# A change to a kernel

A Trainium2 kernel in raw Bass. Each change is traced through the code before it is run; then its result is given, and at the end why.

## The inputs

From the reference program:

~~~python
D_MODEL = 1024
BATCH = 1
SEQ = 256
DEPTH = 2
ATTN_WIDTH = D_MODEL // 2
RNN_WIDTH = D_MODEL - ATTN_WIDTH
DIFF_HEAD_DIM = 64
N_DIFF_HEADS = ATTN_WIDTH // (2 * DIFF_HEAD_DIM)
V_HEAD_DIM = 2 * DIFF_HEAD_DIM
ROT_DIM = DIFF_HEAD_DIM // 4
ROPE_THETA = 500000.0
LRU_BLOCK = 64
N_LRU_BLOCKS = RNN_WIDTH // LRU_BLOCK
CONV_WIDTH = 4
LRU_C = 8.0
D_FF = 4 * D_MODEL
PLE_DIM = 256
Q_BLOCK = 128
EPS = 1e-6
IN_WIDTH = 3 * ATTN_WIDTH + 2 * RNN_WIDTH
DEPTH_2 = 4
N_MIXERS = 3
N_A = (DEPTH_2 + 2) // 3
N_B = (DEPTH_2 + 1) // 3
N_C = DEPTH_2 // 3
N_HEADS = 16
HEAD_DIM = D_MODEL // N_HEADS
D_FF_2 = ((8 * D_MODEL // 3 + 127) // 128) * 128
ROT_DIM_2 = HEAD_DIM // 4
NEG = -1e30
MOBA_BLOCK = 256
MOBA_TOPK = 3
MOBA_Q_CHUNK = 32
MLA_Q_RANK = 384
MLA_KV_RANK = 256
MLA_NOPE = 64
MLA_ROPE = 32
MLA_V = 64
MLA_IN = MLA_Q_RANK + MLA_KV_RANK + MLA_ROPE
_drawn_inputs = setup_inputs
def setup_inputs(seed=0):
    out = dict(first_inputs(seed))
    for name, value in second_inputs(seed + 1).items():
        if name != "x":
            out[name + "_2"] = value
    return out
def setup_inputs(seed=0):
    import zlib
    import numpy as np
    out = dict(_drawn_inputs(seed))
    spreads = {}
    factors = {'lam_q': 3.231,
     'b_gate_a': 8.0,
     'b_gate_x': 8.0,
     'g_ple': 6.744,
     'norm_ffn1_2': 4.065,
     'norm_ffn2_2': 4.866,
     'mla_q_norm_2': 8.0,
     'mla_kv_norm_2': 8.0,
     'final_norm_2': 2.783}
    for name, (base, spread) in spreads.items():
        noise = np.random.default_rng([zlib.crc32(name.encode()), seed]).standard_normal(out[name].shape)
        drawn = base * np.exp(spread * noise) if base else spread * noise
        out[name] = __import__('jax').numpy.asarray(drawn.astype(out[name].dtype))
    for name, factor in factors.items():
        out[name] = (out[name] * factor).astype(out[name].dtype)
    return out
~~~

## The kernel

This version passes the check below. Parts that the changes do not touch are left out, as marked.

~~~python
import math
from contextlib import ExitStack
import numpy as np
import concourse.bass as bass
from concourse import mybir
P = 128
SEQ, D = 256, 1024
TT = SEQ // P
KT = D // P
CH = 2048
RAW, SPLIT = 6, 3
HALF = CH // 2
DEPTH_A, DEPTH_B = 2, 4
# ... lines 14 to 17 left out
HEADS, HD = 16, 64
MLA_QR, MLA_KVR, MLA_ROPE = 384, 256, 32
MLA_HD = HD + MLA_ROPE
MLA_IN = MLA_QR + MLA_KVR + MLA_ROPE
Q_BLOCKS = CH // P
# ... lines 23 to 27 left out
CHUNKS_MIX_A, CHUNKS_PLE = 14, 5
CHUNKS_MLP, CHUNKS_FFN = 2 * PAIRS_A, 3 * PAIRS_B
CHUNKS_MIX_B = {"stick": 16, "moba": 16, "mla": 12}
N_CHUNKS = (DEPTH_A * (CHUNKS_MIX_A + CHUNKS_MLP + CHUNKS_PLE)
            + DEPTH_B * 2 * CHUNKS_FFN + sum(CHUNKS_MIX_B[m] for m in MIXERS))
assert N_CHUNKS % RAW == 0
# ... lines 34 to 40 stand in the diff
    def __init__(self, known, take):
        self.known, self.take = known, take
        self.sems, self.count, self.marks = {}, {}, {}
    def sem(self, name):
# ... lines 45 to 48 left out
    def sig(self, name, key, by=1):
        sem = self.sem(name)
        self.count[name] += by
        assert (name, key) not in self.marks, (name, key)
        self.marks[name, key] = self.count[name]
        return sem, by
    def when(self, name, key):
        return self.sem(name), 1 if self.known is None else self.known[name, key]
# ... lines 57 to 69 left out
def write(nc, known, stream, x, pT, positions, gains, gains_T, lam_qk, lru_cols, gates, consts, out):
    f32, f32r, bf16 = mybir.dt.float32, mybir.dt.float32r, mybir.dt.bfloat16
    ALU, ACT, AX = mybir.AluOpType, mybir.ActivationFunctionType, mybir.AxisListType
    PHASES = phases()
    ctx = ExitStack()
    with ctx:
        def sb(name, shape, dt=f32):
            return ctx.enter_context(nc.sbuf_tensor(name, shape, dt))
        S = Signals(known, lambda name: ctx.enter_context(nc.semaphore(name)))
        sig, when = S.sig, S.when
        raw = sb("raw", [P, RAW, CH])
        w_hi = sb("w_hi", [P, SPLIT, CH], f32r)
        w_lo = sb("w_lo", [P, SPLIT, CH], f32r)
# ... lines 83 to 88 left out
        gain_T = sb("gain_T", [P, N_NORMS + 1, KT])
        rb_diag = sb("rb_diag", [P, 2 * SEQ])
        rb, diag = rb_diag[:, 0:SEQ], rb_diag[:, SEQ:2 * SEQ]
        cst = sb("cst", [P, C_END])
        ropeA = sb("ropeA", [P, 2, SEQ])
        small = sb("small", [P, 256])
        lru_par = sb("lru_par", [P, DEPTH_A, L_END])
        bfc = sb("bfc", [P, 3, P], bf16)
        tri_r = sb("tri_r", [P, P], f32r)
        keep_hi = sb("keep_hi", [P, 2, CAUSAL], f32r)
        acc = ctx.enter_context(nc.psum_tensor("acc", [P, 4, 512], f32))
        tb = ctx.enter_context(nc.psum_tensor("tb", [P, 4, 512], f32))
        ident, rot, fold = cst[:, C_ID:C_ID + P], cst[:, C_ROT:C_ROT + P], cst[:, C_FOLD:C_FOLD + P]
        tri, every, strict = cst[:, C_TRI:C_TRI + P], cst[:, C_ALL:C_ALL + P], cst[:, C_STRICT:C_STRICT + P]
        ident_b, causal_b, strict_b = bfc[:, 0, :], bfc[:, 1, :], bfc[:, 2, :]
        def cut(at, *shape):
            n = int(np.prod(shape))
            v = big[:, at:at + n]
            if len(shape) == 2:
                return v.rearrange("p (a b) -> p a b", a=shape[0])
            if len(shape) == 3:
                return v.rearrange("p (a b c) -> p a b c", a=shape[0], b=shape[1])
            return v
# ... lines 112 to 117 left out
        a_gr, a_xc, a_r, a_i, a_a, a_th = [cut(3072 + 1024 * i, 4, SEQ) for i in range(6)]
        a_x = cut(9216, 4, SEQ + 3)
# ... lines 120 to 137 left out
        lam = small[:, 144:146]
        sp8, sp8n = small[:, 146:154], small[:, 154:162]
        t8a, t8b = small[:, 162:170], small[:, 170:178]
# ... lines 141 to 144 left out
        dots = small[:, 228:232]
        dexp = small[:, 232:236]
        def split_hi(act, c, j=0, i=0):
            k = c + j
            if isinstance(i, int) and k + RAW * i >= N_CHUNKS:
                return
            act.wait_ge(raw_full[k % RAW], 16 * (k // RAW + 1) + 16 * i)
            if k >= SPLIT:
                act.wait_ge(chunk_used, k - SPLIT + 1 + RAW * i)
            act.activation(w_hi[:, k % SPLIT, :], raw[:, k % RAW, :], ACT.Copy).then_inc(hi_done, 1)
        def split_lo(dve, c, j=0, i=0):
            k = c + j
            if isinstance(i, int) and k + RAW * i >= N_CHUNKS:
                return
            dve.wait_ge(hi_done, k + 1 + RAW * i)
            dve.tensor_tensor(w_lo[:, k % SPLIT, :], raw[:, k % RAW, :], w_hi[:, k % SPLIT, :],
                              ALU.subtract).then_inc(lo_done, 1)
        QUARTERS = [slice(0, HALF // 2), slice(HALF // 2, HALF), slice(HALF, CH)]
        def part_hi(act, j):
            act.wait_ge(*(when("half_in", 0) if j < 2 else (raw_full[0], 16)))
            p = QUARTERS[j]
            act.activation(w_hi[:, 0, p], raw[:, 0, p], ACT.Copy).then_inc(*(sig("part_hi", j) if j < 2 else (hi_done, 1)))
        def part_lo(dve, j):
            dve.wait_ge(*(when("part_hi", j) if j < 2 else (hi_done, 1)))
# ... lines 169 to 174 stand in the diff
            pool.tensor_tensor(w_lo[:, k % SPLIT, :], raw[:, k % RAW, :], w_hi[:, k % SPLIT, :],
                               ALU.subtract).then_inc(lo_done, 1)
        def used(eng, k, i=0):
            eng.wait_ge(chunk_used, k + 1 + RAW * i)
        def columns_by_steps(pe, c, dst, tiles, kts, width, i=0, src=None, m=P, after=None):
# ... lines 180 to 185 stand in the diff
            order = [(f, kt) for f in range(tiles) for kt in range(kts)]
            if after is not None:
                order.sort(key=lambda step: step[1])
            for f, kt in order:
                at = kt * width + f * m
                hi, lo = w_hi[:, s, at:at + m], w_lo[:, s, at:at + m]
                if after is not None and f == 0:
                    after(kt)
                pe.matmul(dst(f), hi, src[:, kt, 0, :], start=kt == 0 and (after is None or f == 0), stop=False,
                          skip_group_check=after is not None)
                pe.matmul(dst(f), hi, src[:, kt, 1, :], start=False, stop=False, skip_group_check=after is not None)
                last = pe.matmul(dst(f), lo, src[:, kt, 0, :], start=False, stop=kt == kts - 1,
                                 skip_group_check=after is not None)
# ... lines 199 to 204 left out
        def rows(pe, c, dst, src, kts, n, start, stop, i=0, view=None, acc_done=None, after=None, before_last=None,
                 between=None, by_tile=False):
            pe.wait_ge(lo_done, c + 1 + RAW * i)
# ... lines 208 to 264 left out
        def x_high(act, n, b):
            act.wait_ge(*when("transposed", (n, b)))
            for kt in (2 * b, 2 * b + 1):
                last = act.activation(xT[:, kt, 0, :], tb[:, b, (kt % 2) * SEQ:(kt % 2 + 1) * SEQ], ACT.Copy,
                                      scale=gain_T[:, n, kt:kt + 1])
# ... lines 270 to 273 left out
        def factor_act(act, n, kind):
# ... lines 275 to 279 left out
            if n == BRIDGE + 1:
                for t in range(TT):
                    act.wait_ge(*when("gained", t))
                    act.activation(cut(4096 + D * (2 + t), D), xn[:, t, :], ACT.Square,
                                   accum_out=ss2[:, t:t + 1]).then_inc(*sig("sumsq", (BRIDGE, t)))
                act.wait_ge(*when("meansq", BRIDGE))
                act.activation(rms, ms, ACT.Sqrt).then_inc(*sig("root", BRIDGE))
# ... lines 287 to 291 left out
        def spread_act(act, n, kind):
            if kind not in ("mlp", "ple", "end"):
                act.wait_ge(*when("spread", n))
                act.activation(rb, acc[:, 3, 0:SEQ] if kind == "ffn" else tb[:, 3, 0:SEQ], ACT.Copy).then_inc(*sig("rb", n))
        def spread(pe, n, to=tb[:, 3, 0:SEQ]):
            pe.wait_ge(*when("diag", n))
            pe.matmul(to, every, diag, start=True, stop=True).then_inc(*sig("spread", n))
        def newton(dve, root, mean, a, b, out_, key):
# ... lines 300 to 302 left out
            dve.tensor_tensor(b, a, a, ALU.mult).then_inc(*sig("own", (key, "sq")))
            dve.wait_ge(*when("own", (key, "sq")))
            dve.tensor_tensor(b, b, mean, ALU.mult).then_inc(*sig("own", (key, "xm")))
            dve.wait_ge(*when("own", (key, "xm")))
            dve.tensor_scalar(b, b, -0.5, 1.5, ALU.mult, ALU.add).then_inc(*sig("own", (key, "nt")))
            dve.wait_ge(*when("own", (key, "nt")))
            dve.tensor_tensor(out_, b, a, ALU.mult).then_inc(*sig("own", (key, "rstd")))
# ... lines 310 to 325 left out
                dve.tensor_tensor(r2, first_rstd, first_rstd, ALU.mult).then_inc(*sig("own", "bridge0"))
# ... lines 327 to 329 left out
                dve.tensor_tensor(ss2, ss2, r2, ALU.mult).then_inc(*sig("own", "bridge1"))
# ... lines 331 to 333 left out
                dve.tensor_tensor(rstd, rstd, first_rstd, ALU.mult).then_inc(*sig("own", "bridge2"))
# ... lines 335 to 341 left out
                dve.tensor_tensor(row_scale, rstd, rstd, ALU.mult).then_inc(*sig("own", (n, "scale")))
                dve.wait_ge(*when("own", (n, "scale")))
            if kind == "ffn":
                dve.tensor_scalar(row_scale, rstd, 0.5, None, ALU.mult).then_inc(*sig("own", (n, "scale")))
# ... lines 346 to 354 left out
        def by_rb(dve, dst, src, n, first, factor=None):
# ... lines 356 to 361 left out
        def x_ready(pe, n):
            def after(kt):
# ... lines 364 to 376 left out
        def residual(dve, n, c_last, scale=None):
# ... lines 378 to 388 left out
        def repeat(eng, turns, last_phase, body, at=0):
# ... lines 390 to 599 left out
        def end_dve(dve, n, c_last):
            dve.wait_ge(*when("gain_in", END))
            def add(t, nn):
# ... lines 603 to 630 left out
        def end_act(act):
            def square(t, nn):
                h_ready(act, END, t, nn)
                part = slice(nn * 512, (nn + 1) * 512)
# ... lines 635 to 646 left out
            for t in range(TT):
                act.wait_ge(*when("end_rstd", t))
                act.wait_ge(*when("end_gained", (t, 1 - t)))
                part = slice(0, D) if t == 0 else slice(0, 512)
                act.activation(xn[:, t, part], xn[:, t, part], ACT.Copy, scale=e_rstd[:, t:t + 1])\
                   .then_inc(*sig("normed", (t, 1)))
        def end_pool(pool):
            pool.wait_ge(*when("gain_in", END))
            for t in range(TT):
                for nn in range(2 - t):
                    part = slice(nn * 512, (nn + 1) * 512)
# ... lines 658 to 676 left out
        def ple_act(act, l, c, n):
# ... lines 678 to 683 left out
            for nn in range(2):
                for t in range(TT):
# ... lines 686 to 689 left out
                    act.activation(xn[:, t, nn * 512:(nn + 1) * 512], acc[:, 2 * t + nn, :], ACT.Sigmoid,
                                   scale=rstd[:, t:t + 1]).then_inc(*sig("gate", (l, t, nn)))
# ... lines 692 to 706 left out
                    dve.tensor_tensor(g, tb[:, 2 * nn + t, :], g, ALU.mult).then_inc(*sig("own", ("ple", l, t, nn)))
# ... lines 708 to 760 left out
        def out_dve(dve, n, c):
            def add(t, nn):
# ... lines 763 to 777 left out
        def plan(turned, per_step, ahead):
# ... lines 779 to 785 left out
            steps = []
# ... lines 787 to 791 left out
        PLAN = {"moba": plan(True, 24, 6), "stick": plan(False, 22, 6)}
# ... lines 793 to 802 left out
        class Feed:
# ... lines 804 to 821 left out
            def product(self, e, u, after=None):
                pe, i = self.pe, self.i
                if u == 0:
                    if e >= 3:
                        fed_taken(pe, self.kind, i, e - 3 if e < 5 else e - 2)
                    if e % 3 == 2:
                        self.at = self.v_by_steps(e)
                    else:
                        o = fed_bank(e)
                        self.at = columns_by_steps(pe, self.c + e, lambda f: o[:, f * SEQ:(f + 1) * SEQ],
                                                   2, KT, SEQ, after=after)
                next(self.at, None)
                if u == UNITS - 1:
                    next(self.at, None)
# ... lines 836 to 883 left out
            dve.tensor_tensor(ropeA[:, 1, :], rb, cst[:, C_SINM:C_SINM + SEQ], ALU.mult).then_inc(*sig("own", ("tables", "b", i)))
# ... lines 885 to 890 left out
            dve.tensor_tensor(r, r, sin, ALU.mult).then_inc(*sig("own", ("turn", i, e)))
            dve.wait_ge(*when("own", ("turn", i, e)))
            dve.tensor_tensor(b, b, r, ALU.add).then_inc(*sig("turned", (i, e)))
        def v_take(act, i, c, e):
            used(act, c + e)
            g = e // 3
            for t in range(TT):
                last = act.activation(b_v[:, t, g * SEQ:(g + 1) * SEQ], fed_bank(e)[:, t * SEQ:(t + 1) * SEQ], ACT.Copy,
                                      scale=rstd[:, t:t + 1])
# ... lines 900 to 985 left out
        def softmax_act(act, i, scale, p_T, joined, behind, behind_cat=None):
            for p in range(N_PAIRS + 1):
# ... lines 988 to 998 left out
                if p < N_PAIRS:
                    act.wait_ge(*when("top", (i, p)))
                    for u in range(2):
# ... lines 1002 to 1004 left out
                        last = act.activation(dst[:, P:CAUSAL], tb[:, u, P:CAUSAL], ACT.Exp, bias=nmx[:, hd, 1:2],
                                              scale=scale, accum_out=sm[:, hd, 1:2])
# ... lines 1007 to 1019 left out
                    dve.tensor_reduce(mx[:, pair, 1], tb[:, 0:2, P:CAUSAL], AX.X, ALU.max).then_inc(*sig("own", ("mx", i, p)))
# ... lines 1021 to 1047 left out
        def moba_act(act, i, c, n):
            qkv_act(act, "moba", i, c, n)
            steps = PLAN["moba"][1]
# ... lines 1051 to 1053 left out
        def moba_dve(dve, i, c, n):
            qkv_dve(dve, "moba", i, c, n)
            steps = PLAN["moba"][1]
# ... lines 1057 to 1106 left out
        def stick_act(act, i, c, n):
            qkv_act(act, "stick", i, c, n)
            steps = PLAN["stick"][1]
# ... lines 1110 to 1138 left out
        def stick_dve(dve, i, c, n):
            qkv_dve(dve, "stick", i, c, n)
            steps = PLAN["stick"][1]
# ... lines 1142 to 1150 left out
                    dve.scalar_tensor_tensor(L, z_banks(p), 0.0, e, ALU.max, ALU.add).then_inc(*sig("own", ("l", i, p)))
# ... lines 1152 to 1186 left out
        for k_, unit in enumerate(LAT_UNITS):
# ... lines 1188 to 1350 left out
        def mla_act(act, i, c, n):
# ... lines 1352 to 1367 left out
            for j in range(2):
                act.activation(kv_T[:, j, 0, :], kv_s[:, j * SEQ:(j + 1) * SEQ], ACT.Copy,
                               scale=gain_T[:, N_NORMS, j:j + 1]).then_inc(*sig("kv_hi", (i, j)))
# ... lines 1371 to 1384 left out
        def mla_dve(dve, i, c, n):
            rstd2 = s8[0][:, 0:2]
            def stats(k):
# ... lines 1388 to 1390 left out
                dve.tensor_tensor(raw_ss, tb[:, k, 0:2], rstd2, ALU.mult).then_inc(*sig("own", ("lat_ss", i, k)))
                dve.wait_ge(*when("own", ("lat_ss", i, k)))
                dve.tensor_scalar(s8[1][:, two_], raw_ss, -1.0 / LAT_W[k], EPS, ALU.mult, ALU.add).then_inc(*sig("lat_ms", (i, k)))
                newton(dve, s8[2][:, two_], s8[1][:, two_], s8[3][:, two_], s8[4][:, two_], s8[5][:, two_], ("mla", i, k))
                dve.tensor_tensor(rk, s8[5][:, two_], rstd, ALU.mult).then_inc(*sig("own", ("lat_rk", i, k)))
# ... lines 1396 to 1403 left out
            dve.tensor_tensor(rstd2, rstd, rstd, ALU.mult).then_inc(*sig("own", ("rstd2", i)))
# ... lines 1405 to 1416 left out
            for j in range(2):
                dve.wait_ge(*when("kv_hi", (i, j)))
                dve.scalar_tensor_tensor(kv_T[:, j, 1, :], kv_s[:, j * SEQ:(j + 1) * SEQ], gain_T[:, N_NORMS, j:j + 1],
                                         kv_T[:, j, 0, :], ALU.mult, ALU.subtract).then_inc(*sig("kv_lo", (i, j)))
# ... lines 1421 to 1441 left out
        X0, X1, G0, Q0, K0, G1, Q1, K1, V0, V1, Y0, Y1, O0, O1 = range(CHUNKS_MIX_A)
# ... lines 1443 to 1456 left out
        def mix_a_pe(pe, l, c, n):
            def product(j, between={}, after=None):
                o = A_BANK[j]
                for u, _ in enumerate(columns_by_steps(pe, c + j, lambda f: o[:, f * SEQ:(f + 1) * SEQ], 2, KT, SEQ, after=after)):
                    if u in between:
                        between[u]()
# ... lines 1463 to 1497 left out
            def flip_heads(g):
                pe.wait_ge(*when("o_normed", (l, g)))
                for j in range(2):
                    for t in range(TT):
                        last = pe.transpose(tb[:, g, j * SEQ + t * P:j * SEQ + (t + 1) * P],
                                            a_o[:, t, (2 * g + j) * P:(2 * g + j + 1) * P], ident)
                last.then_inc(*sig("o_T", (l, g)))
            def out_rows(j, between={}, **kw):
# ... lines 1506 to 1518 stand in the diff
            for g in range(8):
                last = pe.matmul(r_bank(g) if g < 4 else i_bank(g - 4), a_bd[:, g, :], a_xc[:, g % 4, :], start=True, stop=True)
                if g == 3:
# ... lines 1522 to 1524 left out
            product(G1)
            pe.wait_ge(*when("gate_sig", l))
            if l == 0:
                pe.wait_ge(*when("masks", 0))
# ... lines 1529 to 1531 left out
            product(Q1)
            pe.wait_ge(*when("exps", ("a", l, 0)))
            scores(1)
            pe.wait_ge(*when("a_taken", (l, G0)))
            turn_weights(0)
            pe.wait_ge(*when("a_taken", (l, G1)))
# ... lines 1538 to 1561 left out
        def mix_a_act(act, l, c, n):
            par = lru_par[:, l, :]
            def raw_copy(j):
                used(act, c + j)
                act.activation(a_dst(j), two(A_BANK[j]), ACT.Copy).then_inc(*sig("a_raw", (l, j)))
            def exps(hd):
# ... lines 1568 to 1570 left out
                for u in range(2):
# ... lines 1572 to 1574 left out
                    last = act.activation(dst[:, P:CAUSAL], tb[:, u, P:CAUSAL], ACT.Exp, bias=nmx[:, m, 1:2],
                                          scale=HD ** -0.5, accum_out=sm[:, m, 1:2])
                last.then_inc(*sig("exps", ("a", l, hd)))
            def flip_copy(hd):
# ... lines 1579 to 1581 left out
                act.activation(att_T[:, 0:CAUSAL], tb[:, 2, 0:CAUSAL], ACT.Copy).then_inc(*sig("flip_out", ("a", l, hd)))
            def values(j):
                used(act, c + j)
                g = j - V0
                for t in range(TT):
                    last = act.activation(a_v[:, t, g * SEQ:(g + 1) * SEQ], A_BANK[j][:, t * SEQ:(t + 1) * SEQ], ACT.Copy,
                                          scale=rstd[:, t:t + 1])
# ... lines 1589 to 1596 left out
                act.wait_ge(*when("o_ms", (l, g)))
                act.activation(s8[1][:, 4 * g:4 * g + 4], s8[0][:, 4 * g:4 * g + 4], ACT.Sqrt)\
                   .then_inc(*sig("root", ("a", l, g)))
            def cat_high(g):
# ... lines 1601 to 1612 stand in the diff
            raw_copy(K0)
            split_hi(act, c, K0 + SPLIT)
            act.wait_ge(*when("gates", (l, 0)))
            for t in range(4):
                act.activation(a_r[:, t, :], r_bank(t), ACT.Sigmoid,
                               bias=par[:, L_BA + t:L_BA + t + 1]).then_inc(*sig("own_act", ("r", l, t)))
            act.wait_ge(*when("gates", (l, 1)))
            for t in range(4):
                last = act.activation(a_i[:, t, :], i_bank(t), ACT.Sigmoid, bias=par[:, L_BX + t:L_BX + t + 1])
            last.then_inc(*sig("gate_sig", l))
            act.wait_ge(*when("own_act", ("r", l, 3)))
            act.wait_ge(*when("factors", 0))
            for t in range(4):
                act.activation(a_a[:, t, :], a_r[:, t, :], ACT.Exp, scale=sp8n[:, 4 * l + t:4 * l + t + 1])
                last = act.activation(a_th[:, t, :], a_r[:, t, :], ACT.Tanh, scale=sp8[:, 4 * l + t:4 * l + t + 1])
# ... lines 1628 to 1635 left out
            act.wait_ge(*when("a_taken", (l, G0)))
            act.wait_ge(*when("a_taken", (l, G1)))
# ... lines 1638 to 1647 left out
            for g in range(2):
                act.wait_ge(*when("lru_y", (l, g)))
                act.activation(cat[:, 4 + 2 * g:6 + 2 * g, 0, :], a_gr[:, 2 * g:2 * g + 2, :], ACT.Copy).then_inc(*sig("y_hi", (l, g)))
# ... lines 1651 to 1663 left out
            split_hi(act, c, Y1 + SPLIT)
            cat_high(1)
            split_hi(act, c, O0 + SPLIT)
        def mix_a_dve(dve, l, c, n):
            par = lru_par[:, l, :]
            def take(j):
                used(dve, c + j)
                by_rb(dve, a_dst(j), two(A_BANK[j]), n, j == X0).then_inc(*sig("a_taken", (l, j)))
            def turn(j):
                b, bank = a_dst(j), two(A_BANK[j])
                dve.wait_ge(*when("rotated", ("a", l, j)))
                dve.tensor_tensor(bank, bank, rb_sin.unsqueeze(1).to_broadcast([P, 2, SEQ]), ALU.mult)
                dve.tensor_tensor(b, b, rb_cos.unsqueeze(1).to_broadcast([P, 2, SEQ]),
                                  ALU.mult).then_inc(*sig("own", ("turn", "a", l, j)))
# ... lines 1678 to 1692 stand in the diff
                dve.wait_ge(*when("scores", ("a", l, hd)))
                dve.tensor_reduce(mx[:, pair, 0], tb[:, 0:2, 0:P], AX.X, ALU.max)
                dve.tensor_reduce(mx[:, pair, 1], tb[:, 0:2, P:CAUSAL], AX.X, ALU.max).then_inc(*sig("own", ("mx", "a", l, hd)))
                dve.wait_ge(*when("own", ("mx", "a", l, hd)))
                dve.tensor_scalar(nmx[:, pair, :], mx[:, pair, :], -(HD ** -0.5), None, ALU.mult).then_inc(*sig("top", ("a", l, hd)))
            def weights(hd):
# ... lines 1699 to 1702 left out
                dve.scalar_tensor_tensor(cf, sm[:, 2 * hd, :], lam[:, l:l + 1], rs[:, 2 * hd + 1, :], ALU.mult,
                                         ALU.mult).then_inc(*sig("own", ("cf", l, hd)))
                dve.wait_ge(*when("own", ("cf", l, hd)))
                dve.scalar_tensor_tensor(p1[:, 0:P], p1[:, 0:P], cf[:, 0:1], p0[:, 0:P], ALU.mult, ALU.add)
                dve.scalar_tensor_tensor(p1[:, P:CAUSAL], p1[:, P:CAUSAL], cf[:, 1:2], p0[:, P:CAUSAL], ALU.mult,
                                         ALU.add).then_inc(*sig("weights", ("a", l, hd)))
# ... lines 1709 to 1714 left out
            def sub_mean(g):
# ... lines 1716 to 1718 left out
                dve.tensor_scalar(s8[0][:, four], s8[2][:, four], 1.0 / P, EPS, ALU.mult, ALU.add).then_inc(*sig("o_ms", (l, g)))
            def sub_norm(g):
                four = slice(4 * g, 4 * g + 4)
# ... lines 1722 to 1727 left out
            def cat_low(g):
                dve.wait_ge(*when("cat_hi", ("a", l, g)))
                dve.scalar_tensor_tensor(cat[:, 2 * g:2 * g + 2, 1, :], two(tb[:, g, :]), par[:, L_SUB:L_END],
                                         cat[:, 2 * g:2 * g + 2, 0, :], ALU.mult, ALU.subtract).then_inc(*sig("cat_lo", ("a", l, g)))
            if l:
                split_lo(dve, c, X0 + SPLIT)
            take(X0)
            take(X1)
            conv(0)
            conv(1)
            split_lo(dve, c, X1 + SPLIT)
# ... lines 1739 to 1745 stand in the diff
            dve.wait_ge(*when("own", ("tables", l)))
            take(G0)
            split_lo(dve, c, G0 + SPLIT)
# ... lines 1749 to 1752 left out
            dve.wait_ge(*when("gate_sig", l))
            dve.tensor_tensor(a_i[:, :, :], a_i[:, :, :], a_xc[:, :, :], ALU.mult).then_inc(*sig("own", ("ix", l)))
            take(G1)
# ... lines 1756 to 1761 stand in the diff
            dve.wait_ge(*when("lru_root", l))
            dve.wait_ge(*when("own", ("ix", l)))
            dve.tensor_tensor(a_i[:, :, :], a_i[:, :, :], a_th[:, :, :], ALU.mult).then_inc(*sig("own", ("b", l)))
            turn(Q1)
            dve.wait_ge(*when("own", ("b", l)))
            for t in range(4):
                last = dve.tensor_tensor_scan(a_xc[:, t, :], a_a[:, t, :], a_i[:, t, :], 0.0, ALU.mult, ALU.add)
# ... lines 1769 to 1777 left out
            for g in range(2):
                part = slice(2 * g, 2 * g + 2)
                dve.tensor_tensor(a_gr[:, part, :], a_gr[:, part, :], a_xc[:, part, :], ALU.mult).then_inc(*sig("lru_y", (l, g)))
            weights(2)
            for g in range(2):
                part = slice(2 * g, 2 * g + 2)
                dve.wait_ge(*when("y_hi", (l, g)))
                dve.tensor_tensor(cat[:, 4 + 2 * g:6 + 2 * g, 1, :], a_gr[:, part, :], cat[:, 4 + 2 * g:6 + 2 * g, 0, :],
                                  ALU.subtract).then_inc(*sig("y_lo", (l, g)))
# ... lines 1787 to 1802 left out
        def start_act(act):
            act.wait_ge(*when("dots", 0))
            act.activation(dexp, dots, ACT.Exp).then_inc(*sig("dexp", 0))
            act.wait_ge(*when("lam_abs", 0))
            act.activation(t8b, t8a, ACT.Exp, scale=-1.0).then_inc(*sig("own_act", "st0"))
            act.wait_ge(*when("own_act", "st0"))
            act.activation(t8b, t8b, ACT.Ln, bias=1.0).then_inc(*sig("lam_ln", 0))
# ... lines 1810 to 1864 stand in the diff
               "mla": (mla_pe, mla_act, mla_dve)}
        raw_full = [S.sem(f"raw_full{s}") for s in range(RAW)]
        hi_done, lo_done, chunk_used = S.sem("hi_done"), S.sem("lo_done"), S.sem("chunk_used")
        hid_t, hid_u, hid_v, hid_g, hid_hi, hid_lo, hid_p, hid_b = [
            S.sem(n_) for n_ in ("hid_t", "hid_u", "hid_v", "hid_g", "hid_hi", "hid_lo", "hid_p", "hid_b")]
        block = ctx.enter_context(nc.Block())
        @block.sync
        def _(sp):
            xv = x.rearrange("(t p) d -> p t d", p=P)
            def load(k, row):
                sp.dma_start(raw[:, k, :], stream[row, :, :]).then_inc(raw_full[k], 16)
            def x_half(j):
                for t in range(TT):
                    part = slice(j * 512, (j + 1) * 512)
                    sp.dma_start(h[:, t, part], xv[:, t, part]).then_inc(*sig(f"x_in{t}{j}", 0, 16))
            x_half(0)
# ... lines 1881 to 1889 stand in the diff
                    sp.wait_ge(lo_done, k + 1 + RAW * i)
                    load(k, i * RAW + (RAW + k))
            for t in range(TT):
                sp.wait_ge(*when("normed", (t, 1)))
                if t:
                    sp.wait_ge(*when("end_half", 0))
                sp.dma_start(out[t * P:(t + 1) * P, :], xn[:, t, :]).then_inc(*sig("stored", t, 16))
            sp.wait_ge(*when("stored", TT - 1))
        @block.gpsimd
        def _(pool):
            pool.memset(a_x[:, :, 0:3], 0.0).then_inc(*sig("zeroed", "x"))
# ... lines 1901 to 1912 stand in the diff
                    for t in range(TT):
                        pool.wait_ge(*when("h_new", (n, t, 1)))
                        pool.tensor_tensor(xn[:, t, :], h[:, t, :], gain[:, :], ALU.mult).then_inc(*sig("gained", t))
# ... lines 1916 to 1919 left out
                if kind == "ple":
                    pool.wait_ge(*when("h_new", (n - 1, 1, 1)))
                    pool.dma_start(p_in, pT[l, :, :, :]).then_inc(*sig("p_in", l, 16))
                    if l == DEPTH_A - 1:
                        pool.dma_start(gain[:, :], gains[0, :].partition_broadcast(P)).then_inc(*sig("gain_in", BRIDGE, 16))
                if kind == "mla":
                    pool.wait_ge(*when("kr_done", l))
                    for g in range(2):
                        pool.tensor_copy(m_k[HD:P, 8 * g:8 * g + 8, :],
                                         kr_buf[HD:P, :].unsqueeze(1).to_broadcast([P - HD, 8, SEQ]))\
                            .then_inc(*sig("k_rope", (l, g)))
                    pool.wait_ge(*when("h_new", (n + 1, 1, 1)))
                    pool.dma_start(gain[:, :], gains[1, :].partition_broadcast(P)).then_inc(*sig("gain_in", N_NORMS - 1, 16))
# ... lines 1933 to 1935 left out
        def _(pe):
# ... lines 1937 to 1940 left out
            pe.wait_ge(*when("ident_in", 0))
# ... lines 1942 to 1946 left out
        def _(act):
            act.dma_start(cst[:, 0:C_ROT], consts[:, 0:C_ROT]).then_inc(*sig("ident_in", 0, 16))
            act.dma_start(gain_T[:, :, :], gains_T).then_inc(*sig("gain_T_in", 0, 16))
            act.preload_act_table_set("sqrt_and_others")
            act.wait_ge(*when("gain_T_in", 0))
            last_kind = None
            for kind, l, c, n in PHASES:
                if n == 0:
                    x_high(act, n, 0)
                    part_hi(act, 0)
                    x_high(act, n, 1)
                    part_hi(act, 1)
# ... lines 1959 to 1965 stand in the diff
                if kind != "end":
                    factor_act(act, n, kind)
                if n == 0:
                    split_hi(act, 2)
                    split_hi(act, SPLIT)
# ... lines 1971 to 1978 left out
        def _(dve):
            dve.memset(warm, 0.0).then_inc(*sig("warm", 0))
            last_kind = None
            for kind, l, c, n in PHASES:
                if n == 0:
# ... lines 1984 to 1987 left out
                    part_lo(dve, 2)
                    x_low(dve, n, 2)
                    x_low(dve, n, 3)
# ... lines 1991 to 2007 stand in the diff
                        split_lo(dve, c, -2 + SPLIT)
                    else:
                        dve.wait_ge(lo_done, c - 1 + SPLIT)
# ... lines 2011 to 2014 left out
                elif kind != "end" and n:
# ... lines 2016 to 2028 left out
def constants():
# ... lines 2030 to 2047 left out
    ang = pos[None, :] * inv[:, None]
# ... lines 2049 to 2056 left out
    ang = pos[None, :] * inv[:, None]
# ... lines 2058 to 2061 left out
    kt = w.shape[0] // P
# ... lines 2063 to 2167 left out
~~~

## The check

Each version is built for the chip and then run in the instruction-level simulator with its race detector on. The run must end, and the outputs must be finite and agree with the reference within bounds. A version can fail by a data race, a semaphore race, a deadlock, NaN or inf, wrong values, a read of memory that it has not written, or a refusal by the build. The simulator fills memory that was never written with NaN and refuses most reads of bytes that still belong to an earlier tile.

## Change 1, to the kernel above

~~~diff
--- before.py
+++ after.py
@@ -34,7 +34,7 @@
 BRIDGE = 3 * DEPTH_A
 N_NORMS = 3 * DEPTH_A + 1 + 3 * DEPTH_B + 1
 C_ID, C_FREQ = 0, P
-C_ROT, C_FOLD, C_TRI, C_ALL, C_STRICT, C_CAUSNEG, C_STRNEG = [P + 1 + i * P for i in range(7)]
+C_ALL, C_ROT, C_FOLD, C_TRI, C_STRICT, C_CAUSNEG, C_STRNEG = [P + 1 + i * P for i in range(7)]
 C_COSM, C_SINM, C_TURN, C_END = [8 * P + 1 + i * SEQ for i in range(4)]
 L_CONV, L_CONVB, L_BA, L_BX, L_LAM, L_SUB, L_END = 0, 16, 20, 24, 28, 32, 33
 class Signals:
@@ -169,6 +169,17 @@
             p = QUARTERS[j]
             dve.tensor_tensor(w_lo[:, 0, p], raw[:, 0, p], w_hi[:, 0, p],
                               ALU.subtract).then_inc(*(sig("part_lo", j) if j < 2 else (lo_done, 1)))
+        HALVES = [slice(0, HALF), slice(HALF, CH)]
+        def next_hi(act, j):
+            if j == 0:
+                act.wait_ge(raw_full[1], 16)
+            p = HALVES[j]
+            act.activation(w_hi[:, 1, p], raw[:, 1, p], ACT.Copy).then_inc(*(sig("next_hi", 0) if j == 0 else (hi_done, 1)))
+        def next_lo(dve, j):
+            dve.wait_ge(*(when("next_hi", 0) if j == 0 else (hi_done, 2)))
+            p = HALVES[j]
+            dve.tensor_tensor(w_lo[:, 1, p], raw[:, 1, p], w_hi[:, 1, p],
+                              ALU.subtract).then_inc(*(sig("next_lo", 0) if j == 0 else (lo_done, 1)))
         def pool_lo(pool, k):
             pool.wait_ge(hi_done, k + 1)
             pool.wait_ge(lo_done, k)
@@ -180,6 +191,8 @@
             src = xT if src is None else src
             if c == 0:
                 pe.wait_ge(*when("part_lo", 0))
+            elif c == 1:
+                pe.wait_ge(*when("next_lo", 0))
             else:
                 pe.wait_ge(lo_done, c + 1 + RAW * i)
             s = c % SPLIT
@@ -1506,13 +1519,16 @@
                 at_ = 2 * ((j - Y0 + 2) % 4)
                 rows(pe, c + j, acc_tn, lambda kt: cat[:, at_ + kt, :, :], 2, 2, j == Y0, j == O1, view=wide,
                      between=between, **kw)
+            def second_half(kt):
+                if kt == KT // 2:
+                    pe.wait_ge(lo_done, 2)
             product(X0, after=x_ready(pe, n))
-            if l == 0:
-                pe.wait_ge(*when("const_in", 0))
-            product(X1, {8: lambda: spread(pe, n)} if l == 0 else {})
+            product(X1, {8: lambda: spread(pe, n)} if l == 0 else {}, after=second_half if l == 0 else None)
             product(G0, {2: lambda: spread(pe, n)} if l else {})
             pe.wait_ge(*when("rb", n))
             product(Q0)
+            if l == 0:
+                pe.wait_ge(*when("const_in", 0))
             product(K0, {7: lambda: rotate(Q0)})
             pe.wait_ge(*when("conv", (l, 3)))
             pe.wait_ge(*when("gates_in", l))
@@ -1601,12 +1617,23 @@
                 act.wait_ge(*when("o_T", (l, g)))
                 act.activation(cat[:, 2 * g:2 * g + 2, 0, :], two(tb[:, g, :]), ACT.Copy, scale=par[:, L_SUB:L_END])\
                    .then_inc(*sig("cat_hi", ("a", l, g)))
+            def first_tap(t):
+                act.wait_ge(*when("a_taken", (l, X0 if t < 2 else X1)))
+                act.activation(a_xc[:, t, :], a_x[:, t, 0:SEQ], ACT.Identity, bias=par[:, L_CONVB + t:L_CONVB + t + 1],
+                               scale=par[:, L_CONV + t:L_CONV + t + 1]).then_inc(*sig("tap", (l, t)))
             if l:
                 split_hi(act, c, X0 + SPLIT)
             spread_act(act, n, "mix_a")
-            split_hi(act, c, X1 + SPLIT)
             if l == 0:
+                split_hi(act, c, X1 + SPLIT)
+                act.wait_ge(*when("cols_in", 0))
+                for t in range(4):
+                    first_tap(t)
                 start_act(act)
+            else:
+                for t in range(4):
+                    first_tap(t)
+                split_hi(act, c, X1 + SPLIT)
             split_hi(act, c, G0 + SPLIT)
             raw_copy(Q0)
             split_hi(act, c, Q0 + SPLIT)
@@ -1678,15 +1705,11 @@
                 dve.wait_ge(*when("own", ("turn", "a", l, j)))
                 dve.tensor_tensor(b, b, bank, ALU.add).then_inc(*sig("turned", ("a", l, j)))
             def conv(t):
-                dve.wait_ge(*when("a_taken", (l, X0 if t < 2 else X1)))
-                for k_ in range(4):
+                for k_ in range(1, 4):
                     src = a_x[:, t, k_:k_ + SEQ]
                     w = par[:, L_CONV + 4 * k_ + t:L_CONV + 4 * k_ + t + 1]
-                    if k_ == 0:
-                        ins = dve.tensor_scalar(a_xc[:, t, :], src, w, par[:, L_CONVB + t:L_CONVB + t + 1], ALU.mult, ALU.add)
-                    else:
-                        dve.wait_ge(*when("own", ("cv", l, t, k_ - 1)))
-                        ins = dve.scalar_tensor_tensor(a_xc[:, t, :], src, w, a_xc[:, t, :], ALU.mult, ALU.add)
+                    dve.wait_ge(*(when("tap", (l, t)) if k_ == 1 else when("own", ("cv", l, t, k_ - 1))))
+                    ins = dve.scalar_tensor_tensor(a_xc[:, t, :], src, w, a_xc[:, t, :], ALU.mult, ALU.add)
                     ins.then_inc(*(sig("conv", (l, t)) if k_ == 3 else sig("own", ("cv", l, t, k_))))
             def stats(hd):
                 pair = slice(2 * hd, 2 * hd + 2)
@@ -1739,7 +1762,11 @@
             conv(2)
             conv(3)
             if l == 0:
-                start_factors(dve)
+                dve.wait_ge(*when("const_in", 0))
+                dve.tensor_copy(bfc[:, 0, :], ident)
+                dve.tensor_copy(tri_r[:, :], tri)
+                dve.tensor_copy(bfc[:, 1, :], cst[:, C_CAUSNEG:C_CAUSNEG + P])
+                dve.tensor_copy(bfc[:, 2, :], cst[:, C_STRNEG:C_STRNEG + P]).then_inc(*sig("masks", 0))
                 dve.wait_ge(*when("sines", 0))
             dve.tensor_tensor(rb_cos, rb, ropeA[:, 0, :], ALU.mult)
             dve.tensor_tensor(rb_sin, rb, ropeA[:, 1, :], ALU.mult).then_inc(*sig("own", ("tables", l)))
@@ -1756,6 +1783,8 @@
             stats(0)
             dve.wait_ge(*when("decay", l))
             dve.scalar_tensor_tensor(a_th[:, :, :], a_r[:, :, :], 1.0, a_th[:, :, :], ALU.add, ALU.mult).then_inc(*sig("lru_m", l))
+            if l == 0:
+                dve.wait_ge(*when("factors", 0))
             weights(0)
             split_lo(dve, c, G1 + SPLIT)
             stats(1)
@@ -1810,55 +1839,66 @@
             act.wait_ge(*when("angle", 0))
             act.activation(ropeA[:, 1, :], cut(1024, SEQ), ACT.Sin)
             act.activation(ropeA[:, 0, :], cut(1536, SEQ), ACT.Sin).then_inc(*sig("sines", 0))
-        def in_turn(dve, part):
+        def in_turn(pool, part):
             steps = [0]
             def own(ins):
                 steps[0] += 1
-                ins.then_inc(*sig("own", (part, steps[0])))
-                dve.wait_ge(*when("own", (part, steps[0])))
+                ins.then_inc(*sig("own_pool", (part, steps[0])))
+                pool.wait_ge(*when("own_pool", (part, steps[0])))
             return own
-        def start_dots(dve):
-            own = in_turn(dve, "dots")
-            dve.wait_ge(*when("start_in", 1))
-            dve.wait_ge(*when("gain_T_in", 0))
-            own(dve.tensor_tensor(gain_T[:, BRIDGE + 1, :], gain_T[:, BRIDGE + 1, :], gain_T[:, BRIDGE, :], ALU.mult))
+        def start_dots(pool):
+            own = in_turn(pool, "dots")
+            pool.wait_ge(*when("cols_in", 0))
+            pool.wait_ge(*when("lam_in", 0))
+            pool.wait_ge(*when("gain_T_in", 0))
             prod = cut(512, 256)
-            own(dve.tensor_tensor(prod, cut(0, 256), cut(256, 256), ALU.mult))
-            dve.tensor_reduce(dots, prod.rearrange("p (a d) -> p a d", a=4), AX.X, ALU.add).then_inc(*sig("dots", 0))
-            dve.scalar_tensor_tensor(t8a.rearrange("p (l t) -> p l t", l=2), lru_par[:, :, L_LAM:L_SUB], -1.0,
-                                     lru_par[:, :, L_LAM:L_SUB], ALU.mult, ALU.max).then_inc(*sig("lam_abs", 0))
-        def start_factors(dve):
-            own = in_turn(dve, "factors")
-            dve.wait_ge(*when("dexp", 0))
+            own(pool.tensor_tensor(prod, cut(0, 256), cut(256, 256), ALU.mult))
+            terms, n_ = prod.rearrange("p (a d) -> p a d", a=4), HD // 2
+            while n_ > 1:
+                own(pool.tensor_tensor(terms[:, :, 0:n_], terms[:, :, 0:n_], terms[:, :, n_:2 * n_], ALU.add))
+                n_ //= 2
+            pool.tensor_tensor(dots.unsqueeze(2), terms[:, :, 0:1], terms[:, :, 1:2], ALU.add).then_inc(*sig("dots", 0))
+            lam_of = lru_par[:, :, L_LAM:L_SUB]
+            over, under = [t8.rearrange("p (l t) -> p l t", l=2) for t8 in (t8a, t8b)]
+            own(pool.tensor_scalar(over, lam_of, 0.0, None, ALU.max))
+            own(pool.tensor_scalar(under, lam_of, 0.0, None, ALU.min))
+            pool.tensor_tensor(t8a, t8a, t8b, ALU.subtract).then_inc(*sig("lam_abs", 0))
+            own(pool.tensor_tensor(gain_T[:, BRIDGE + 1, :], gain_T[:, BRIDGE + 1, :], gain_T[:, BRIDGE, :], ALU.mult))
+        def start_factors(pool):
+            own = in_turn(pool, "factors")
+            pool.wait_ge(*when("dexp", 0))
             for l in range(DEPTH_A):
                 init = 0.8 - 0.6 * math.exp(-0.3 * l)
                 g = lru_par[:, l, L_SUB:L_END]
-                own(dve.tensor_tensor(lam[:, l:l + 1], dexp[:, 2 * l + 1:2 * l + 2], dexp[:, 2 * l:2 * l + 1], ALU.subtract))
-                own(dve.tensor_scalar(lam[:, l:l + 1], lam[:, l:l + 1], -init, None, ALU.add))
-                own(dve.tensor_scalar(g, g, 1.0 - init, None, ALU.mult))
-            own(dve.tensor_scalar(sp8.rearrange("p (l t) -> p l t", l=2), lru_par[:, :, L_LAM:L_SUB], -1.0, 0.0, ALU.mult, ALU.max))
-            dve.wait_ge(*when("lam_ln", 0))
-            own(dve.tensor_tensor(sp8, sp8, t8b, ALU.add))
-            own(dve.tensor_scalar(sp8, sp8, 8.0, None, ALU.mult))
-            dve.tensor_scalar(sp8n, sp8, -1.0, None, ALU.mult).then_inc(*sig("factors", 0))
-        def start_angles(dve):
-            own = in_turn(dve, "angles")
-            dve.wait_ge(*when("places_in", 0))
-            dve.wait_ge(*when("ident_in", 0))
+                own(pool.tensor_tensor(lam[:, l:l + 1], dexp[:, 2 * l + 1:2 * l + 2], dexp[:, 2 * l:2 * l + 1], ALU.subtract))
+                own(pool.tensor_scalar(lam[:, l:l + 1], lam[:, l:l + 1], -init, None, ALU.add))
+                own(pool.tensor_scalar(g, g, 1.0 - init, None, ALU.mult))
+            own(pool.tensor_scalar(sp8.rearrange("p (l t) -> p l t", l=2), lru_par[:, :, L_LAM:L_SUB], -1.0, 0.0, ALU.mult, ALU.max))
+            pool.wait_ge(*when("lam_ln", 0))
+            own(pool.tensor_tensor(sp8, sp8, t8b, ALU.add))
+            own(pool.tensor_scalar(sp8, sp8, 8.0, None, ALU.mult))
+            pool.tensor_scalar(sp8n, sp8, -1.0, None, ALU.mult).then_inc(*sig("factors", 0))
+        def start_angles(pool):
+            own = in_turn(pool, "angles")
+            pool.wait_ge(*when("places_in", 0))
+            pool.wait_ge(*when("ident_in", 0))
             ang, turns, angc, tmp = cut(1024, SEQ), cut(1280, SEQ), cut(1536, SEQ), cut(1792, SEQ)
-            own(dve.tensor_copy(ang, ropeA[:, 1, :].bitcast(mybir.dt.int32)))
-            own(dve.tensor_scalar(ang, ang, cst[:, C_FREQ:C_FREQ + 1], None, ALU.mult))
+            own(pool.tensor_copy(ang, ropeA[:, 1, :].bitcast(mybir.dt.int32)))
+            own(pool.tensor_scalar(ang, ang, cst[:, C_FREQ:C_FREQ + 1], None, ALU.mult))
             magic = 1.5 * 2.0 ** 23
-            own(dve.tensor_scalar(turns, ang, 1.0 / (2 * math.pi), magic, ALU.mult, ALU.add))
-            own(dve.tensor_scalar(turns, turns, magic, None, ALU.subtract))
+            own(pool.tensor_scalar(turns, ang, 1.0 / (2 * math.pi), magic, ALU.mult, ALU.add))
+            own(pool.tensor_scalar(turns, turns, magic, None, ALU.subtract))
             p1 = 6.28125
             p2 = float(np.float32(round((2 * math.pi - p1) * 2 ** 20) / 2 ** 20))
             p3 = 2 * math.pi - p1 - p2
             for part in (p1, p2, p3):
-                own(dve.scalar_tensor_tensor(ang, turns, -part, ang, ALU.mult, ALU.add))
-            own(dve.tensor_scalar(ang, ang, 3.1415925, -3.1415925, ALU.min, ALU.max))
-            own(dve.scalar_tensor_tensor(tmp, ang, -1.0, ang, ALU.mult, ALU.max))
-            dve.tensor_scalar(angc, tmp, -1.0, math.pi / 2, ALU.mult, ALU.add).then_inc(*sig("angle", 0))
+                own(pool.tensor_scalar(tmp, turns, -part, None, ALU.mult))
+                own(pool.tensor_tensor(ang, ang, tmp, ALU.add))
+            own(pool.tensor_scalar(ang, ang, 3.1415925, -3.1415925, ALU.min, ALU.max))
+            own(pool.tensor_scalar(tmp, ang, 0.0, None, ALU.max))
+            own(pool.tensor_scalar(turns, ang, 0.0, None, ALU.min))
+            own(pool.tensor_tensor(tmp, tmp, turns, ALU.subtract))
+            pool.tensor_scalar(angc, tmp, -1.0, math.pi / 2, ALU.mult, ALU.add).then_inc(*sig("angle", 0))
         MIX = {"mix_a": (mix_a_pe, mix_a_act, mix_a_dve), "mlp": (mlp_pe, mlp_act, mlp_dve),
                "ple": (ple_pe, ple_act, ple_dve), "ffn": (ffn_pe, ffn_act, ffn_dve),
                "stick": (stick_pe, stick_act, stick_dve), "moba": (moba_pe, moba_act, moba_dve),
@@ -1881,9 +1921,9 @@
             sp.dma_start(raw[:, 0, 0:HALF], stream[0, :, 0:HALF]).then_inc(*sig("half_in", 0, 16))
             x_half(1)
             sp.dma_start(raw[:, 0, HALF:CH], stream[0, :, HALF:CH]).then_inc(raw_full[0], 16)
-            load(1, 1)
-            sp.dma_start(cst[:, C_ROT:C_END], consts[:, C_ROT:C_END]).then_inc(*sig("const_in", 0, 16))
-            for k in range(2, RAW):
+            for k in range(1, RAW):
+                if k == 4:
+                    sp.dma_start(cst[:, C_ROT:C_END], consts[:, C_ROT:C_END]).then_inc(*sig("const_in", 0, 16))
                 load(k, k)
             with sp.Fori(0, N_CHUNKS // RAW - 1) as i:
                 for k in range(RAW):
@@ -1901,12 +1941,16 @@
             pool.wait_ge(*when("half_in", 0))
             pool.dma_start(ropeA[:, 1, :].bitcast(mybir.dt.int32), positions.partition_broadcast(P)).then_inc(*sig("places_in", 0, 16))
             pool.wait_ge(raw_full[1], 16)
-            pool.dma_start(lru_par[:, :, :], lru_cols).then_inc(*sig("start_in", 0, 16))
-            pool.dma_start(cut(0, 512), lam_qk.partition_broadcast(P)).then_inc(*sig("start_in", 1, 16))
+            pool.dma_start(lru_par[:, :, :], lru_cols).then_inc(*sig("cols_in", 0, 16))
+            pool.dma_start(cut(0, 512), lam_qk.partition_broadcast(P)).then_inc(*sig("lam_in", 0, 16))
+            start_angles(pool)
+            start_dots(pool)
             for kind, l, c, n in PHASES:
                 if kind == "mix_a":
                     pool.wait_ge(*when("sumsq", (n, 1)))
                     pool.dma_start(a_bd, gates[l, :, :]).then_inc(*sig("gates_in", l, 16))
+                    if l == 0:
+                        start_factors(pool)
                 if n == BRIDGE + 1:
                     pool.wait_ge(*when("gain_in", BRIDGE))
                     pool.wait_ge(*when("h_new", (n, 1, 1)))
@@ -1959,7 +2003,8 @@
                     part_hi(act, 2)
                     x_high(act, n, 2)
                     x_high(act, n, 3)
-                    split_hi(act, 1)
+                    next_hi(act, 0)
+                    next_hi(act, 1)
                 elif kind != "end":
                     norm_act(act, n)
                     split_hi(act, c, -1 + SPLIT)
@@ -1991,17 +2036,11 @@
                     for t in range(TT):
                         for half_ in range(2):
                             h_ready(dve, n, t, half_)
-                    split_lo(dve, 1)
+                    next_lo(dve, 0)
+                    next_lo(dve, 1)
                     factor_dve(dve, n, kind)
                     split_lo(dve, 2)
-                    start_dots(dve)
                     split_lo(dve, 3)
-                    start_angles(dve)
-                    dve.wait_ge(*when("const_in", 0))
-                    dve.tensor_copy(bfc[:, 0, :], ident)
-                    dve.tensor_copy(tri_r[:, :], tri)
-                    dve.tensor_copy(bfc[:, 1, :], cst[:, C_CAUSNEG:C_CAUSNEG + P])
-                    dve.tensor_copy(bfc[:, 2, :], cst[:, C_STRNEG:C_STRNEG + P]).then_inc(*sig("masks", 0))
                 elif kind != "end":
                     norm_dve(dve, n, last_kind)
                     if last_kind not in ("ffn", "mlp"):
~~~

### Trace

1. The diff, in order.
   - Constants: `C_ALL` moves to P+1 and `C_ROT` to 2P+1.
   - Chunk 1 is split into halves by `next_hi` and `next_lo`, on raw and w_hi/w_lo slot 1. `columns_by_steps` waits on `next_lo` for c == 1.
   - PE: the `const_in` wait moves behind Q0, and X1 gets `after=second_half`.
   - ACT: `first_tap` writes `a_xc`. DVE: `conv` starts at k_ = 1.
   - DVE: the mask copies move, and a `factors` wait is added before `weights(0)`.
   - Pool: takes `start_dots`, `start_factors` and `start_angles`.
   - SP: the constant load moves to just before chunk 4. `start_in` becomes `cols_in` and `lam_in`.

2. Constants. `cst[:, 0:C_ROT]` is now columns 0 to 256, which hold ident, freq and `every`. The second load covers 257 to C_END, so no column is lost. Is `every` read before it arrives? `spread` runs in X1 on PE, after `pe.wait_ge(*when("ident_in", 0))`. Another early user of the first load is `start_angles`, which waits on `ident_in`. `rotate(Q0)` runs in K0, after the moved `const_in`. The host-side filling is in lines left out. The views use the names, so nothing printed contradicts the new order.

3. Chunk 1 halves. HALF is 1024 and the width is 256, so kt 0..3 reads columns 0..1023 and kt 4..7 reads 1024..2047. ACT does half 0 after `raw_full[1]` ≥ 16, then half 1 with hi_done reaching 2. DVE half 0 waits on `next_hi`, and half 1 waits on hi_done ≥ 2 and takes lo_done to 2. PE waits on `next_lo` before kt 0, and `second_half(4)` waits on lo_done ≥ 2. Could f = 1 at kt 4 run before that wait? The sort by kt is stable, so f = 0 comes first at each kt and `after` fires there.
   - Reload: SP waits for lo_done ≥ 2 before reusing raw slot 1, and chunk 4 waits for chunk_used ≥ 2 before reusing w slot 1. Both are posted after the last half.

4. PSUM for X1. With `after` given, start is true only at f = 0, kt = 0. The two outputs are 256 columns each of one bank. The Trainium skill's PSUM page says that such a start clears the bits of the whole bank, so the first f = 1 matmul without start overwrites, and later ones add. Is the `spread` put in at step 8 a second start in the same bank? It targets `tb[:, 3]`, while X1 goes to `A_BANK[X1]`, whose lines are left out. The spread was already inside X1 before, and its `rb` reader is unchanged. A start in X1's bank would also have cleared the f = 1 bits in the old order, where f = 1 was still open. So the banks differ.

5. `first_tap`. It computes scale·x + bias per partition, the same affine as the removed `tensor_scalar`. Both operands are [P,1] columns of `lru_par`. At l = 0 ACT waits on `cols_in`, and DVE reaches `lru_par` through `tap`. `a_x` is ordered by `a_taken`. The three zero columns come from Pool's memset, whose waiter is in a line left out. The old conv waited only on `a_taken` before reading them, so DVE had to hold that order by `take`, and ACT inherits it through `a_taken`. Does `a_xc` overwrite something in use? `a_taken` follows `rb`, which follows the sums of squares of the phase, so older scratch is finished.

6. Waits around the tap, as a cycle test.
   - l = 0: ACT does spread_act (needs spread in X1), split_hi(4) (needs chunks 0 and 1 used), then taps (need take X0 and X1). DVE takes both before conv(0). PE needs nothing from conv until after K0. K0 needs chunk 4's low half, which DVE makes after conv(1), and that needs only taps 0 and 1.
   - l = 1: `rb` comes from G0 step 2. G0 is chunk c+2, split before the phase. Take X0 then proceeds, the taps run, and split_hi(c+4) follows. Q0 is chunk c+3, split first. No cycle.

7. Pool start. `start_angles` waits on `places_in` and `ident_in`, and each step but the last waits on its own `own_pool` value. The GPSIMD page of the Trainium skill says that consecutive Pool instructions are no barrier between cores; here each core reads back only its own partitions. All operands are SBUF. The three-part subtraction becomes a product into tmp and an add. tmp is read only after its wait. |ang| = max(ang,0) − min(ang,0), with `turns` free by then. ACT writes `ropeA[:, 1]` only after `angle`, so after the int32 read.

8. `start_dots`. The terms are 64 long: n_ = 32, 16, 8, 4, 2 fold down to two, and the final add of columns 0 and 1 gives `dots` [P,4,1]. |lam| goes to t8a by max minus min. ACT overwrites t8b after `lam_abs`, so Pool's read is over. The write to `gain_T[:, BRIDGE + 1]` now comes after `lam_abs`; is it seen at norm 7? Pool waits for it, later posts `factors`, and ACT and DVE both wait on `factors`. Ordered.

9. `start_factors`. Pool waits for sumsq, issues the gates DMA, then waits on `dexp` and `lam_ln`, both from start_act. start_act waits on `dots`, `lam_abs` and `angle`, all posted by Pool before its phase loop. No cycle. Readers: ACT uses sp8 and sp8n after `factors`; DVE reads lam in weights after its new wait; the scaled L_SUB column is read by cat_high and cat_low later still. DVE's conv columns are other bytes of `lru_par`.

10. Scratch at 0..2047 of `big`. Pool now fills 1024..2047 earlier than DVE did. The n = 0 square scratch is in lines left out; the printed one begins at 6144. The later writer, `raw_copy(Q0)`, comes after start_act on ACT, hence after Pool's `dots` and `angle`. No printed overlap.

11. Masks. DVE waits on `const_in` before the copies and posts `masks`. PE waits on `masks` before scores. `ident` reached DVE through the transposes. SP's constant load waits on nothing from the loop.

12. Semaphores. `tap`, `next_hi`, `next_lo` and `own_pool` each have one incrementing engine, and `cols_in` and `lam_in` are separate, so two DMAs in flight do not share a count.

13. Forecast: the riskiest access is ACT's read of `a_x[:, t, 0:SEQ]` with `lru_par`, closed by `a_taken` and `cols_in`. What remains is the unseen scratch placement and the unseen constant filling. A pass is expected.

Verdict before the run: it passes the check (chance of passing: 82 in 100).

### Result

The version passed the check. It also gave the right result on a Trainium2 chip.

## Why change 1 passed

A near version failed with a semaphore race:

~~~text
SemaphoreRace: Activation (I-11014) waits for semaphore $128 start_in >= 16, which can be met by Pool (I-143) (incremented it to 16) and also by Pool (I-144) (incremented it to 32): on hardware the wait may pass after either.
~~~

From that version to this one:

~~~diff
--- before.py
+++ after.py
@@ -1627,5 +1627,5 @@
             if l == 0:
                 split_hi(act, c, X1 + SPLIT)
-                act.wait_ge(*when("start_in", 0))
+                act.wait_ge(*when("cols_in", 0))
                 for t in range(4):
                     first_tap(t)
@@ -1849,6 +1849,6 @@
         def start_dots(pool):
             own = in_turn(pool, "dots")
-            pool.wait_ge(*when("start_in", 0))
-            pool.wait_ge(*when("start_in", 1))
+            pool.wait_ge(*when("cols_in", 0))
+            pool.wait_ge(*when("lam_in", 0))
             pool.wait_ge(*when("gain_T_in", 0))
             prod = cut(512, 256)
@@ -1942,6 +1942,6 @@
             pool.dma_start(ropeA[:, 1, :].bitcast(mybir.dt.int32), positions.partition_broadcast(P)).then_inc(*sig("places_in", 0, 16))
             pool.wait_ge(raw_full[1], 16)
-            pool.dma_start(lru_par[:, :, :], lru_cols).then_inc(*sig("start_in", 0, 16))
-            pool.dma_start(cut(0, 512), lam_qk.partition_broadcast(P)).then_inc(*sig("start_in", 1, 16))
+            pool.dma_start(lru_par[:, :, :], lru_cols).then_inc(*sig("cols_in", 0, 16))
+            pool.dma_start(cut(0, 512), lam_qk.partition_broadcast(P)).then_inc(*sig("lam_in", 0, 16))
             start_angles(pool)
             start_dots(pool)
~~~

The easiest place to break was the pair of Pool DMAs that bring in `lru_cols` and `lam_qk`. Both can be in flight at once. In the near version both add 16 to one semaphore, `start_in`, and the Activation wait before `first_tap` asks for `start_in` >= 16. The message names the pair: I-143 takes it to 16, I-144 to 32, and "on hardware the wait may pass after either".

The Trainium skill's DMA page gives the same rule: the 16 counts engines that finish independently, so two DMAs in flight on one semaphore can fill each other's count. The tap could then read `par[:, L_CONV + t:...]` before `lru_par` has landed.

This version posts `sig("cols_in", 0, 16)` and `sig("lam_in", 0, 16)`. Each name has its own semaphore, so 16 on `cols_in` can come only from the `lru_cols` load. ACT waits on it before the taps; Pool waits on both in `start_dots`.

The kernel before the change also used one `start_in` for both loads, but the printed wait there is `when("start_in", 1)`, the full 32, which only both loads together can reach. The need for the columns alone, on ACT, made the first value a wait target. This version passed the check and gave the right result on the chip.

The trace in hindsight. Step 12 decided it: "`cols_in` and `lam_in` are separate, so two DMAs in flight do not share a count". Step 13 named the read of `lru_par` closed by `cols_in`.

Step 3 says reload and reuse waits are "both posted after the last half"; `chunk_used` is incremented by lines left out, so only the `lo_done` part is printed. Step 7 says "each step but the last waits on its own `own_pool` value", which the code bears out. Step 10's "the printed one begins at 6144" is right for t = 0 (4096 + 1024 · 2), but that line belongs to n == BRIDGE + 1, not to n = 0.

Steps 2, 4, 5 and 10 rested in part on left-out lines: the constant filling, `A_BANK`, the waiter on `zeroed` and the n = 0 scratch. The pass and the chip result leave no failure from them in those runs.

To carry over. When a change adds a wait for the first of two DMAs that share a semaphore and may both be in flight, check that no other DMA's increments can meet that value; give each its own semaphore or wait for the full total.
